# A change to a kernel

A Trainium2 kernel in Tile. Each change is traced through the code before it is run; then its result is given, and at the end why.

## The inputs

From the reference program:

~~~python
D_MODEL = 1024
BATCH = 1
SEQ = 4096
DEPTH = 1
D_MIX = D_MODEL
ATT_HEADS = 8
ATT_HEAD_DIM = 64
ATT_WIDTH = ATT_HEADS * ATT_HEAD_DIM
KV_LATENT = 128
IDX_HEADS = 8
IDX_DIM = 32
TOPK_MAX = 256
Q_BLOCK = 128
SSM_WIDTH = D_MIX - ATT_WIDTH
GROUP_CH = 16
N_GROUPS = SSM_WIDTH // GROUP_CH
STATE = 64
DT_MIN = 0.001
DT_MAX = 0.1
LN_EPS = 1e-5
RMS_EPS = 1e-6
DEEPNORM_ALPHA = (2 * DEPTH) ** 0.25
DEEPNORM_BETA = (8 * DEPTH) ** -0.25
SPLITS = (ATT_WIDTH, KV_LATENT, IDX_HEADS * IDX_DIM, IDX_DIM, IDX_HEADS, ATT_WIDTH, SSM_WIDTH, SSM_WIDTH)
D_IN = sum(SPLITS)
kernel_name = 'hymba_dsa_s5_deepnorm_trunk'
_drawn_inputs = setup_inputs
def setup_inputs(seed: int = 0) -> dict:
    key = jax.random.key(seed)
    ks = jax.random.split(key, 19)
    f = jnp.float32
    L = DEPTH
    nrm = jax.random.normal
    x = nrm(ks[0], (BATCH, SEQ, D_MODEL), f)
    w_in = nrm(ks[1], (L, D_MODEL, D_IN), f) * (D_MODEL ** -0.5)
    kv_norm_g = 1.0 + 0.1 * nrm(ks[2], (L, KV_LATENT), f)
    w_uk = nrm(ks[3], (L, ATT_HEADS, KV_LATENT, ATT_HEAD_DIM), f) * (KV_LATENT ** -0.5)
    w_uv = nrm(ks[4], (L, ATT_HEADS, KV_LATENT, ATT_HEAD_DIM), f) * (KV_LATENT ** -0.5) * DEEPNORM_BETA
    log_dt = jax.random.uniform(ks[5], (L, N_GROUPS), f, minval=math.log(DT_MIN), maxval=math.log(DT_MAX))
    n = jnp.arange(STATE, dtype=f)
    a_re = -0.5 + 0.01 * nrm(ks[6], (L, N_GROUPS, STATE), f)
    a_im = jnp.pi * n + 0.01 * nrm(ks[7], (L, N_GROUPS, STATE), f)
    b_re = nrm(ks[8], (L, N_GROUPS, STATE, GROUP_CH), f) * ((2 * GROUP_CH) ** -0.5)
    b_im = nrm(ks[9], (L, N_GROUPS, STATE, GROUP_CH), f) * ((2 * GROUP_CH) ** -0.5)
    c_re = nrm(ks[10], (L, N_GROUPS, GROUP_CH, STATE), f) * ((2 * STATE) ** -0.5)
    c_im = nrm(ks[11], (L, N_GROUPS, GROUP_CH, STATE), f) * ((2 * STATE) ** -0.5)
    d_skip = nrm(ks[12], (L, N_GROUPS, GROUP_CH), f)
    w_glu = nrm(ks[13], (L, SSM_WIDTH, 2 * SSM_WIDTH), f) * (SSM_WIDTH ** -0.5)
    b_glu = 0.01 * nrm(ks[14], (L, 2 * SSM_WIDTH), f)
    w_out = nrm(ks[15], (L, D_MIX, D_MODEL), f) * (D_MIX ** -0.5) * DEEPNORM_BETA
    ln_g = 1.0 + 0.1 * nrm(ks[16], (L, D_MODEL), f)
    ln_b = 0.01 * nrm(ks[17], (L, D_MODEL), f)
    return {'x': x, 'w_in': w_in, 'kv_norm_g': kv_norm_g, 'w_uk': w_uk, 'w_uv': w_uv,
            'log_dt': log_dt, 'a_re': a_re, 'a_im': a_im, 'b_re': b_re, 'b_im': b_im,
            'c_re': c_re, 'c_im': c_im, 'd_skip': d_skip, 'w_glu': w_glu, 'b_glu': b_glu,
            'w_out': w_out, 'ln_g': ln_g, 'ln_b': ln_b}
def setup_inputs(seed=0):
    import zlib
    import numpy as np
    out = dict(_drawn_inputs(seed))
    spreads = {}
    factors = {'kv_norm_g': 8.0,
     'w_uk': 3.473,
     'w_uv': 2.896,
     'log_dt': 64.0,
     'a_re': 64.0,
     'a_im': 64.0,
     'b_re': 64.0,
     'b_im': 64.0,
     'c_re': 64.0,
     'c_im': 64.0,
     'b_glu': 64.0,
     'ln_b': 5.794}
    for name, (base, spread) in spreads.items():
        noise = np.random.default_rng([zlib.crc32(name.encode()), seed]).standard_normal(out[name].shape)
        drawn = base * np.exp(spread * noise) if base else spread * noise
        out[name] = __import__('jax').numpy.asarray(drawn.astype(out[name].dtype))
    for name, factor in factors.items():
        out[name] = (out[name] * factor).astype(out[name].dtype)
    return out
~~~

## The kernel

This version passes the check below. Parts that the changes do not touch are left out, as marked.

~~~python
import math
from contextlib import ExitStack
import concourse.bass as bass
import concourse.tile as tile
from concourse import mybir
from concourse._compat import with_exitstack
from concourse.masks import make_identity
import concourse._compat as _compat
def _quiet(name, *args, **kwargs):
    pass
_compat.warn_once_per_call_stack = _quiet
_compat.log.warn_once_per_call_stack = _quiet
bass.log.warn_once_per_call_stack = _quiet
FT = mybir.dt.float32
FR = mybir.dt.float32r
BF = mybir.dt.bfloat16
I32 = mybir.dt.int32
AF = mybir.ActivationFunctionType
OP = mybir.AluOpType
AX = mybir.AxisListType
PSUM = bass.MemoryType.PSUM
DRAM = bass.MemoryType.DRAM
P = 128
S = 4096
D = 1024
KD = D // P
NT = S // P
C = 512
NCH = S // C
HEADS = 8
HD = 64
NSEL = 256
G = 32
GC = 16
ST = 64
L = 8
NK = S // L
BIG = 2.0 ** 100
OUTSIDE = -2.0 ** 90
SPARE = -2.0 ** 95
# ... lines 41 to 43 left out
AIM = NSEL - 4.5
# ... lines 45 to 47 left out
OFF_Q, OFF_CKV, OFF_QI, OFF_KW, OFF_GA, OFF_U, OFF_GS = 0, 512, 640, 896, 936, 1448, 1960
# ... lines 49 to 53 left out
def ft(ap):
    return ap.bitcast(FT)
# ... lines 56 to 61 left out
):
    nc = tc.nc
    PE, DVE, ACT, POOL, SP = nc.tensor, nc.vector, nc.scalar, nc.gpsimd, nc.sync
    consts = ctx.enter_context(tc.tile_pool(name="consts", bufs=1))
    dram = ctx.enter_context(tc.tile_pool(name="dram", bufs=1, space=DRAM))
    def split(hi, lo, src, scale=1.0):
        ACT.activation(hi, src, AF.Copy, scale=scale)
        if scale == 1.0:
            DVE.tensor_tensor(lo, src, ft(hi), op=OP.subtract)
        else:
            DVE.scalar_tensor_tensor(lo, src, scale, ft(hi), op0=OP.mult, op1=OP.subtract)
    def mm3(ps, lh, ll, rh, rl, first, last):
        PE.matmul(ps, lh, rh, start=first, stop=False)
        PE.matmul(ps, lh, rl, start=False, stop=False)
        PE.matmul(ps, ll, rh, start=False, stop=last)
    ident = consts.tile([P, P], FT, name="ident")
    make_identity(nc, ident)
    ones = consts.tile([P, P], FT, name="ones")
# ... lines 80 to 82 left out
    POOL.affine_select(out=capm, in_=capm, pattern=[[-1, P]], compare_op=OP.is_ge, fill=OUTSIDE, base=0,
                       channel_multiplier=1)
    kvg = consts.tile([P, 1], FT, name="kvg")
    SP.dma_start(kvg, kv_g[0].rearrange("(p o) -> p o", o=1))
    epsr = consts.tile([P, 1], FT, name="epsr")
    DVE.memset(epsr, RMS_EPS)
    bigc = consts.tile([P, 1], FT, name="bigc")
    DVE.memset(bigc, BIG)
    epsl = consts.tile([P, 1], FT, name="epsl")
    DVE.memset(epsl, LN_EPS)
    qT_d = dram.tile([512, S], FT, name="qT_d")
    ga_d = dram.tile([512, S], FT, name="ga_d")
    gs_d = dram.tile([512, S], FT, name="gs_d")
    u_d = dram.tile([512, L, NK], FT, name="u_d")
    y_d = dram.tile([512, L, NK], FT, name="y_d")
    c_d = dram.tile([P, S], FT, name="c_d")
    pk_d = dram.tile([G, P, NPK], FT, name="pk_d")
    w_d = dram.tile([22, P, 2, KD, P], FT, name="w_d")
    qs_d = dram.tile([NT // 2, P, HEADS, 2 * P], FT, name="qs_d")
    mask_d = dram.tile([S, S], BF, name="mask_d")
    v_d = dram.tile([HEADS, P, NT, P], FT, name="v_d")
    k_d = dram.tile([HEADS, P, S], FT, name="k_d")
    o_d = dram.tile([HEADS, P, S], FT, name="o_d")
    w_v = w_in[0].rearrange("(k p) e -> p k e", p=P)
    x_v = x[0].rearrange("(a p) d -> p a d", p=P)
# ... lines 108 to 124 stand in the diff
    spare = one.tile([P, 8], FT, name="spare")
    DVE.memset(spare, SPARE)
    neg1 = one.tile([P, 1], FT, name="neg1")
    DVE.memset(neg1, -1.0)
    half1 = one.tile([P, 1], FT, name="half1")
    DVE.memset(half1, 0.5)
    zc = one.tile([P, NT], FT, name="zc")
    gc = one.tile([P, NT], FT, name="gc")
    ic = one.tile([P, NT], FT, name="ic")
    fl = one.tile([P, NT], FT, name="fl")
    sdl = one.tile([P, NT], FT, name="sdl")
    DVE.memset(fl, 0.0)
    DVE.memset(sdl, 1.0)
    with ExitStack() as ph:
# ... lines 139 to 142 left out
        POOL.iota(n_, pattern=[[P, NT]], base=1, channel_multiplier=1, allow_small_or_imprecise_dtypes=True)
        DVE.tensor_scalar(n_, n_, float(NSEL + 1), None, op0=OP.max)
        DVE.reciprocal(p_, n_)
        DVE.tensor_scalar(p_, p_, AIM, None, op0=OP.mult)
        DVE.tensor_scalar(q_, p_, -1.0, 1.0, op0=OP.mult, op1=OP.add)
        DVE.tensor_tensor(q_, p_, q_, op=OP.min)
        ACT.activation(t_, q_, AF.Ln)
        ACT.activation(t_, t_, AF.Sqrt, scale=-2.0)
        DVE.tensor_scalar(q_, t_, 0.04481, 0.99229, op0=OP.mult, op1=OP.add)
        DVE.tensor_tensor(q_, q_, t_, op=OP.mult)
        DVE.tensor_scalar(q_, q_, 1.0, None, op0=OP.add)
        DVE.reciprocal(q_, q_)
        DVE.tensor_scalar(a_, t_, 0.27061, 2.30753, op0=OP.mult, op1=OP.add)
        DVE.tensor_tensor(a_, a_, q_, op=OP.mult)
        DVE.tensor_tensor(zc, t_, a_, op=OP.subtract)
        DVE.tensor_scalar(m_, p_, 0.5, -2.0, op0=OP.is_gt, op1=OP.mult)
        DVE.tensor_scalar(m_, m_, 1.0, None, op0=OP.add)
        DVE.tensor_tensor(zc, zc, m_, op=OP.mult)
        DVE.tensor_tensor(a_, zc, zc, op=OP.mult)
        ACT.activation(a_, a_, AF.Exp, scale=-0.5)
        DVE.scalar_tensor_tensor(ic, a_, 1.0 / math.sqrt(2 * math.pi), n_, op0=OP.mult, op1=OP.mult)
        DVE.reciprocal(gc, ic)
    def score(i, dst, tie):
        W = P * (i + 1)
        a = i % 2
        qst = wk.tile([P, HEADS, P], FR, name="qst")
        POOL.dma_start(qst, qs_d[i // 2, :, :, a * P:(a + 1) * P])
        for s0 in range(0, W, 1024):
            n = min(1024, W - s0)
            for h in range(HEADS):
                r = wk.tile([P, 1024], FT, name="relu", bufs=4)
                for q0 in range(0, n, C):
                    m = min(C, n - q0)
                    nn = (m + 255) // 256 * 256
                    pi = psi.tile([P, C], FT, name="ps_i")
                    PE.matmul(pi[:, :nn], qst[:, h, :], kst[:, s0 + q0:s0 + q0 + nn], start=True, stop=True)
                    ACT.activation(r[:, q0:q0 + m], pi[:, :m], AF.Relu)
                o = dst[:, s0:s0 + n]
# ... lines 181 to 188 stand in the diff
        SP.dma_start(mask_d[i * P:(i + 1) * P, :W], m[:, :W])
    def causal_only(i):
        W = P * (i + 1)
        m = wk.tile([P, S + 16], BF, name="m", bufs=1)
        if W > P:
            DVE.memset(m[:, :W - P], 0.0)
        DVE.tensor_scalar(m[:, W - P:W], capm, 0.0, BIG, op0=OP.is_lt, op1=OP.mult)
        store_mask(i, m)
    def buffers(group):
        per = 2 if P * (group[-1] + 1) <= S // 2 else 1
        out = []
        for k, i in enumerate(group):
            if k % per == 0:
                b = wk.tile([P, S + 16], FT, name="acc", bufs=4)
# ... lines 203 to 283 stand in the diff
        for i, v in zip(group, xs):
            score(i, v, False)
        def count(dst, thr, op):
            for k, i in enumerate(group):
                W = P * (i + 1)
                junk = wk.tile([P, S], mybir.dt.uint8, name="junk_d", bufs=1)
                t = thr if isinstance(thr, float) else thr[:, k:k + 1]
                DVE.tensor_scalar(junk[:, :W], xs[k][:, :W], t, None, op0=op, op1=OP.add,
                                  accum_out=dst[:, k:k + 1])
        cnt = wk.tile([P, 4], FT, name="s_1")[:, :n]
        ints = wk.tile([P, 5, 4], I32, name="ints")
        key, flip, cand, fb, upd = (ints[:, r, :n] for r in range(5))
        DVE.memset(key, 0)
        count(cnt, 0.0, OP.is_ge)
        DVE.tensor_scalar(flip, cnt, NSEL - 0.5, -1.0, op0=OP.is_lt, op1=OP.mult)
        for b in range(30, -1, -1):
            DVE.tensor_scalar(cand, key, 1 << b, None, op0=OP.bitwise_or)
            DVE.tensor_tensor(fb, cand, flip, op=OP.bitwise_xor)
            count(cnt, ft(fb), OP.is_ge)
            DVE.tensor_scalar(upd, cnt, NSEL - 0.5, None, op0=OP.is_ge)
            DVE.copy_predicated(key, upd, cand)
        DVE.tensor_tensor(fb, key, flip, op=OP.bitwise_xor)
        thr = ft(fb)
        count(cnt, thr, OP.is_gt)
        DVE.tensor_scalar(cnt, cnt, -1.0, float(NSEL), op0=OP.mult, op1=OP.add)
        for k, i in enumerate(group):
            W = P * (i + 1)
            v = xs[k][:, :W]
            eq = wk.tile([P, S], mybir.dt.uint8, name="junk_d", bufs=1)[:, :W]
            m = wk.tile([P, S + 16], BF, name="m", bufs=1)
            cum = m.bitcast(mybir.dt.int16)[:, :W]
            DVE.tensor_scalar(eq, v, thr[:, k:k + 1], None, op0=OP.is_equal)
            DVE.tensor_tensor_scan(cum, eq, eq, 0.0, op0=OP.add, op1=OP.max)
            DVE.scalar_tensor_tensor(eq, cum, cnt[:, k:k + 1], eq, op0=OP.is_le, op1=OP.mult)
            DVE.scalar_tensor_tensor(m[:, :W], v, thr[:, k:k + 1], eq, op0=OP.is_gt, op1=OP.add)
            DVE.tensor_scalar(m[:, :W], m[:, :W], 0.5, BIG, op0=OP.is_lt, op1=OP.mult)
            store_mask(i, m)
    with ExitStack() as ph:
        xp = ph.enter_context(tc.tile_pool(name="p_x", bufs=1))
        wp = ph.enter_context(tc.tile_pool(name="p_w", bufs=2))
        sm = ph.enter_context(tc.tile_pool(name="p_s", bufs=1))
        pst = ph.enter_context(tc.tile_pool(name="p_t", bufs=4, space=PSUM))
        selh = sm.tile([P, 4, P], FR, name="selh")
        sell = sm.tile([P, 4, P], FR, name="sell")
        kselh = sm.tile([P, P], FR, name="kselh")
        ksell = sm.tile([P, P], FR, name="ksell")
        for t in (selh, sell, kselh, ksell):
            DVE.memset(ft(t), 0.0)
        for h in range(4):
            for r in range(4):
                dst = selh if r < 2 else sell
                DVE.tensor_copy(dst[:, h, 32 * r:32 * r + 32], ident[:, 32 * h:32 * h + 32])
# ... lines 336 to 367 stand in the diff
                if n == "kk":
                    cf = sm.tile([P, C], FT, name="sq")
                    SP.dma_start(cf, c_d[:, cs])
                    ch = sm.tile([P, C], FR, name="qh")
                    cl = sm.tile([P, C], FR, name="ql")
                    split(ch, cl, cf)
                    for h in range(HEADS):
                        ps = pst.tile([P, C], FT, name="ps_x")
                        mm3(ps, w[:, 0, h, :], w[:, 1, h, :], ch, cl, True, True)
                        kt = sm.tile([P, C], FT, name="st", bufs=3).bitcast(FR)
                        ACT.activation(kt, ps, AF.Copy)
                        DVE.tensor_tensor(kt[64:128], ps[64:128], ft(kt[64:128]), op=OP.subtract)
                        SP.dma_start(k_d[h, :, cs], ft(kt))
                    continue
                if n == "vv":
                    for a in range(4):
                        bs = slice(a * P, (a + 1) * P)
                        ps = pst.tile([P, HEADS, HD], FT, name="ps_x")
                        mm3(ps, ch[:, bs], cl[:, bs], w[:, 0, :, 0:HD], w[:, 1, :, 0:HD], True, True)
                        for r in range(2):
                            hs = slice(4 * r, 4 * r + 4)
                            st = sm.tile([P, 4, P], FT, name="st", bufs=3).bitcast(FR)
                            split(st[:, :, 0:HD], st[:, :, HD:P], ps[:, hs])
                            SP.dma_start(v_d[hs, :, 4 * c + a, :].rearrange("h p v -> p h v"), ft(st))
# ... lines 392 to 398 stand in the diff
                    split(qh, ql, ps, 32 ** -0.5)
                    for h in range(4):
                        p2 = pst.tile([P, C], FT, name="ps_x")
                        PE.matmul(p2, selh[:, h, :], qh, start=True, stop=False)
                        PE.matmul(p2, sell[:, h, :], ql, start=False, stop=True)
                        st = sm.tile([P, C], FT, name="st", bufs=3)
                        ACT.activation(st, p2, AF.Copy)
                        SP.dma_start(qs_d[2 * c:2 * c + 2, :, 4 * j + h, :].rearrange("a p t -> p a t"),
                                     st.rearrange("p (a t) -> p a t", a=2))
                elif n == "kw":
                    kwf = sm.tile([P, C], FT, name="st", bufs=3)
                    DVE.tensor_copy(kwf, ps)
                    kh = sm.tile([P, C], FR, name="qh")
                    kl = sm.tile([P, C], FR, name="ql")
                    split(kh, kl, ps)
                    p2 = pst.tile([P, C], FT, name="ps_x")
                    PE.matmul(p2, kselh, kh, start=True, stop=False)
                    PE.matmul(p2, ksell, kl, start=False, stop=True)
                    ACT.activation(kst[:, cs], p2, AF.Copy)
                    p2 = pst.tile([P, C], FT, name="ps_x")
                    for a in range(4):
                        PE.transpose(p2[:, a * P:(a + 1) * P], kwf[:, a * P:(a + 1) * P], ident)
                    ACT.activation(wi[:, 4 * c:4 * c + 4, :], p2.rearrange("p (a b) -> p a b", a=4)[:, :, 32:40],
                                   AF.Copy, scale=HEADS ** -0.5)
                elif n == "ckv":
                    craw = sm.tile([P, C], FT, name="st", bufs=3)
                    ACT.activation(craw, ps, AF.Copy)
# ... lines 426 to 435 stand in the diff
                    rows = slice(j * P, (j + 1) * P)
                    if n == "u":
                        ACT.activation(st.rearrange("p (t k) -> p t k", t=L),
                                       ps.rearrange("p (k t) -> p t k", t=L), AF.Copy)
                        SP.dma_start(u_d[rows, :, c * C // L:(c + 1) * C // L],
                                     st.rearrange("p (t k) -> p t k", t=L))
                        continue
                    if n == "q":
                        ACT.activation(st, ps, AF.Copy, scale=-HD ** -0.5)
                    else:
                        ACT.activation(st, ps, AF.Silu)
                    dst = {"q": qT_d, "ga": ga_d, "gs": gs_d}[n]
                    SP.dma_start(dst[rows, cs], st)
        def parameters():
            room = [wk.tile([P, S + 16], FT, name="acc", bufs=4) for _ in range(2)]
            at = [0, 0]
            def new(*shape, dtype=FT, parts=P):
                n = math.prod(shape)
                r = 0 if at[0] + n <= S else 1
                v = room[r][:parts, at[r]:at[r] + n]
                at[r] += n
                assert at[r] <= S
                if dtype != FT:
                    v = v.bitcast(dtype)
                if len(shape) == 2:
                    v = v.rearrange("p (a b) -> p a b", a=shape[0])
                if len(shape) == 3:
                    v = v.rearrange("p (a b c) -> p a b c", a=shape[0], b=shape[1])
                return v
# ... lines 465 to 475 left out
                ps = pst.tile([P, C], FT, name="ps_x")
# ... lines 477 to 519 left out
            p1, p2, p3 = 6.28125, 1.9340515136718750e-3, 1.2556659146019e-06
# ... lines 521 to 590 left out
            DVE.tensor_tensor(t6, Br, bc(fi), op=OP.mult)
            DVE.tensor_tensor(col("BBs"), col("BBs"), t6, op=OP.subtract)
            cnat = new(2, 2, ST)
            for j in range(4):
                g8 = slice(8 * j, 8 * j + 8)
                for dst, src in ((cnat[:, 0, 0], c_re), (cnat[:, 0, 1], c_im), (cnat[:, 1, 0], c_im),
                                 (cnat[:, 1, 1], c_re)):
                    SP.dma_start(dst, src[0, g8].rearrange("g c p -> (g c) p"))
                for v, dst in enumerate((col("Cn"), col("Cs"))):
                    ps = pst.tile([P, C], FT, name="ps_x")
                    PE.transpose(ps[:, :P], cnat[:, v].rearrange("p a b -> p (a b)"), ident)
                    o, i_ = dst[:, g8], ps[:, :P].rearrange("p (g c) -> p g c", g=8)
                    if v == 0:
                        DVE.tensor_scalar(o, i_, nsgn, None, op0=OP.mult)
# ... lines 605 to 621 stand in the diff
    DVE.memset(lost, 0.0)
    for i in range(2, NT):
        DVE.tensor_scalar(lost[:, i:i + 1], fl[:, i:i + 1], -1.0 / BIG, float(P * (i + 1) - NSEL), op0=OP.mult,
                          op1=OP.add)
    DVE.tensor_tensor(lost, lost, lost, op=OP.mult)
    DVE.tensor_scalar(sdl, sdl, 2.0 ** -70, None, op0=OP.is_lt)
    DVE.tensor_tensor(lost, lost, sdl, op=OP.add)
    DVE.tensor_scalar(lost, lost, 0.0625, None, op0=OP.is_gt)
    DVE.tensor_reduce(lo1, lost, axis=AX.X, op=OP.add)
    pl = psi.tile([P, C], FT, name="ps_i")
    PE.matmul(pl[:1, :1], lo1, ones[:, 0:1], start=True, stop=True)
    DVE.tensor_copy(lo2, pl[:1, :1])
    n_lost = nc.values_load(lo2[:1, :1], min_val=0, max_val=P * NT)
    with tc.If(n_lost != 0):
        for g in GROUPS:
            select_any(g)
    idxs.close()
    dens = ctx.enter_context(tc.tile_pool(name="dens", bufs=1))
    den = dens.tile([P, NT, HEADS], FT, name="den")
    GH = 2
    NB = G // GH
    s5p = ctx.enter_context(ExitStack())
    s5o = s5p.enter_context(tc.tile_pool(name="s_o", bufs=1, side="right"))
    mt = s5p.enter_context(tc.tile_pool(name="s_m", bufs=2, side="right"))
    ps5 = s5p.enter_context(tc.tile_pool(name="s_5", bufs=1, space=PSUM, side="right"))
    mcol = s5o.tile([P, L], FT, name="mcol")
    DVE.tensor_reduce(mcol, ident.rearrange("p (c t) -> p t c", t=L), axis=AX.X, op=OP.add)
    jm = s5o.tile([P, P], FT, name="jm")
    DVE.tensor_copy(jm[:, 0:64], ident[:, 64:128])
    DVE.tensor_copy(jm[:, 64:128], ident[:, 0:64])
    class Batch:
        def __init__(self, b):
            self.b = b
            self.pk = mt.tile([P, GH, NPK], FT, name="pk")
            SP.dma_start(self.pk, pk_d[b * GH:(b + 1) * GH].rearrange("g p k -> p g k"))
            self.U = mt.tile([P, GH, NK], FT, name="U")
            SP.dma_start(self.U, self.rows(u_d))
            self.M1 = s5o.tile([P, GH, GC, L], FT, name="M1")
            self.CA = s5o.tile([P, GH, GC, L + 1], FT, name="CA")
            self.RM = mt.tile([P, GH, P], FT, name="RM")
            self.Tz = mt.tile([P, GH, P], FT, name="Tz")
            self.X = mt.tile([P, GH, NK + 1], FT, name="X")
            POOL.memset(self.X[:, :, 0:1], 0.0)
            tt = POOL.tensor_tensor
            for dst, u, pu, v, pv, n, op in ((self.M1, "BB", "PRr", "BBs", "PIr", L, OP.add),
                                             (self.CA, "Cn", "PR", "Cs", "PI", L + 1, OP.subtract)):
                shape = [P, GH, GC, n]
# ... lines 669 to 678 left out
            shape = [P, GH, P]
# ... lines 680 to 699 left out
        def kernels(self):
# ... lines 701 to 714 left out
            shape = [P, GH, P]
            POOL.tensor_tensor(t9, ident[:, None, :].to_broadcast(shape), self.col("D").to_broadcast(shape),
                               op=OP.mult)
# ... lines 718 to 729 left out
        def blocks(self):
# ... lines 731 to 736 left out
            for k, first in rounds:
                d = 1 << k
                n = (P - first) // (2 * d) + 1
                new, old = (slice(f, f + (n - 1) * 2 * d + 1, 2 * d) for f in (first, first - d))
                shape = [P, 2, GH, n]
# ... lines 742 to 770 left out
    def all_steps():
        batches = [Batch(0), Batch(1)]
        before = None
        for b in range(NB):
# ... lines 775 to 779 left out
            if before:
                for step in before:
                    yield step
                    for _ in range(S5_GAPS[1]):
                        yield None
                if b + 1 < NB:
                    batches.append(Batch(b + 1))
                for _ in range(S5_GAPS[2]):
                    yield None
            before = second
        for _ in range(S5_GAPS[2]):
            yield None
        for step in before:
            yield step
            for _ in range(S5_GAPS[1]):
                yield None
    S5_GAPS = (2, 1, 20)
    s5_steps = all_steps()
    wg = []
    PW, LEAD, HOLD, AHEAD, MB, SC = 1024, 5, 2, 3, 12, 16
    PE_E, DVE_E, ACT_E = (mybir.EngineType.PE, mybir.EngineType.DVE, mybir.EngineType.Activation)
    with ExitStack() as ph:
        kp = ph.enter_context(tc.tile_pool(name="a_h", bufs=5))
        qp = ph.enter_context(tc.tile_pool(name="a_q", bufs=2))
        wk = ph.enter_context(tc.tile_pool(name="a_k", bufs=2))
        ps_s = ph.enter_context(tc.tile_pool(name="a_s", bufs=3, space=PSUM))
        ps_t = ph.enter_context(tc.tile_pool(name="a_t", bufs=3, space=PSUM))
        ps_o = ph.enter_context(tc.tile_pool(name="a_o", bufs=1, space=PSUM))
        KT, V, Q = {}, {}, {}
        def load_kv(h, k):
            KT[h, k] = kp.tile([P, 1024], FR, name="KT")
            POOL.dma_start(KT[h, k], k_d[h, :, k * 1024:(k + 1) * 1024])
            V[h, k] = kp.tile([P, 8, P], FR, name="V")
            POOL.dma_start(V[h, k], v_d[h, :, 8 * k:8 * k + 8, :])
# ... lines 814 to 822 left out
        class Pair:
# ... lines 824 to 830 left out
            def start(self, a, k):
                W, i, s0 = self.W[a], 2 * self.j + a, k * C
# ... lines 833 to 842 left out
            def score(self, a, k):
                h, j, W = self.h, self.j, self.W[a]
                if k * C % PW == 0:
                    self.start(a, k)
                mx = self.mx[:, a]
                QH, QL = Q[h, j // 4]
                qs = slice((j % 4) * 256 + a * P, (j % 4) * 256 + (a + 1) * P)
                s0 = k * C
                n = min(C, W - s0)
                nn = (n + 255) // 256 * 256
                ps = ps_s.tile([P, C], FT, name="ps_s")
                kk = KT[h, s0 // 1024][:, s0 % 1024:s0 % 1024 + nn]
                PE.matmul(ps[:, :nn], QH[:, qs], kk, start=True, stop=False)
                PE.matmul(ps[:, :nn], QL[:, qs], kk, start=False, stop=True)
                o = slice(s0 % PW, s0 % PW + n)
                DVE.tensor_tensor_reduce(self.sc[a][-1][:, o], ps[:, :n], self.mb[a][:, o], 1.0, TOP, OP.add, OP.min,
                                         mx[:, k:k + 1])
                nch = self.nch[a]
                if k == nch - 1:
                    nm = mx[:, 0:1]
                    if nch > 1:
                        nm = mx[:, 8:9]
                        DVE.tensor_reduce(nm, mx[:, :nch], axis=AX.X, op=OP.min)
                    self.exps[a] = [(nm, r, e0) for r, e0 in enumerate(range(0, W, PW))]
# ... lines 867 to 884 left out
                pl_ = wk.tile([P, 2, 256], FR, name="pl", bufs=4)
# ... lines 886 to 907 left out
        waiting = []
# ... lines 909 to 911 left out
        def exp_next(force=False):
            if waiting and (force or waiting[0][0] <= done):
                _, p, a = waiting.pop(0)
                p.exp(a)
        def score_next():
# ... lines 917 to 928 left out
            if k == p.nch[a] - 1:
                waiting.extend((done + HOLD, p, a) for _ in p.exps[a])
        def glu_weights():
# ... lines 932 to 934 left out
            wgp = ctx.enter_context(tc.tile_pool(name="g_w", bufs=1, side="right", reuse_waits="tile"))
            wgh = wgp.tile([P, 4, D], FR, name="wgh")
            wgl = wgp.tile([P, 4, D], FR, name="wgl")
            with tc.tile_pool(name="g_s", bufs=1, side="right", reuse_waits="tile") as st:
# ... lines 939 to 947 left out
        for n, p in enumerate(pairs):
            following = ends[min(n + 2, len(pairs))] - ends[n + 1]
            values += [(p, b, ends[n + 1] + LEAD + following * b // p.nb) for b in range(0, p.nb, 2)]
        with tc.manual_schedule(engines={PE_E, DVE_E, ACT_E}):
            for n in range(-AHEAD, len(values)):
                if n + AHEAD < len(values):
                    p, b, want = values[n + AHEAD]
                    more = False
# ... lines 956 to 978 left out
    with ExitStack() as ph:
        H = C // 2
        NH = S // H
        pool = lambda name, bufs: ph.enter_context(tc.tile_pool(name=name, bufs=bufs, reuse_waits="tile"))
        wk, wp, ld = pool("o_k", 2), pool("o_w", 1), pool("o_l", 1)
# ... lines 984 to 990 left out
        M = {}
# ... lines 992 to 1003 left out
            gs = wk.tile([P, 4, H], FT, name="gs")
            SP.dma_start(gs, gs_d[:, cs].rearrange("(e p) t -> p e t", p=P))
            ga = wk.tile([P, 4, H], FT, name="ga")
# ... lines 1007 to 1041 left out
                xs = wk.tile([P, D], FT, name="xs")
# ... lines 1043 to 1053 left out
                mv = wk.tile([P, 2], FT, name="mv")
# ... lines 1055 to 1076 left out
                    ws = wk.tile([P, D], FT, name="xs")
# ... lines 1078 to 1088 left out
def kernel(**inputs):
# ... lines 1090 to 1096 left out
    for name in _INS:
        a = _np.ascontiguousarray(inputs[name])
        arrays[f"in_{name}_dram"] = a
        args.append(nc.dram_tensor(f"in_{name}_dram", a.shape, _mybir.dt.from_np(a.dtype), kind="ExternalInput").ap())
    for i, (shape, dtype) in enumerate(_OUTS):
        dt = _mybir.dt.from_np(_np.dtype(dtype))
        args.append(nc.dram_tensor(f"out_{i}_dram", shape, dt, kind="ExternalOutput").ap())
# ... lines 1104 to 1108 left out
~~~

## The check

Each version is built for the chip and then run in the instruction-level simulator with its race detector on. The run must end, and the outputs must be finite and agree with the reference within bounds. A version can fail by a data race, a semaphore race, a deadlock, NaN or inf, wrong values, a read of memory that it has not written, or a refusal by the build. The simulator fills memory that was never written with NaN and refuses most reads of bytes that still belong to an earlier tile. Tile gives a tile its slot at its first write; tiles of one tag take their slots in the order in which the code first writes them, while other ready work may be reordered; a deadlock over slots is found when the kernel is built. The race detector takes semaphore waits and drains, with what follows from them, as order. Queue order serves between TensorE's matmuls and transposes, except in the row-tile case below; on another engine it does not order a compute instruction's write after an earlier compute instruction's read, whatever the distance. It also counts as data races, when nothing orders them, two engines on one PSUM bank and 32-partition quadrant, reads included; two matmuls from different row tiles of one tiling mode into one bank and quadrant; and two Pool instructions in which different Q7 cores both read or both write the same 16 partitions, the cores being counted from each operand's start partition. A wait on an engine's compute instruction covers its earlier compute instructions. Most reads of SBUF or PSUM bytes last written under another tensor's name are refused, padding included.

## Change 1, to the kernel above

~~~diff
--- before.py
+++ after.py
@@ -108,17 +108,20 @@
     COLS = ([("kw", 0, OFF_KW), ("qi", 0, OFF_QI), ("qi", 1, OFF_QI + P), ("ckv", 0, OFF_CKV)]
             + [("u", j, OFF_U + P * j) for j in range(4)] + [("q", j, OFF_Q + P * j) for j in range(4)]
             + [("ga", j, OFF_GA + P * j) for j in range(4)] + [("gs", j, OFF_GS + P * j) for j in range(4)] + [("kk", 0, 0), ("vv", 0, 0)])
-    GROUPS = [[i, i + 1] for i in range(2, 16, 2)] + [[i] for i in range(16, NT)]
+    GROUPS = [[i, i + 1] for i in range(2, NT, 2)]
     ORDER = GROUPS[:7] + GROUPS[:6:-1]
+    SB, XB, KB, EARLY = 4, 4, 9, 2
+    PEN = 2048
     PAT = "DA"
+    PPEN = range(0, 0)
     idxs = ctx.enter_context(ExitStack())
     one = idxs.enter_context(tc.tile_pool(name="i_one", bufs=1))
     wk = idxs.enter_context(tc.tile_pool(name="i_wk", bufs=2))
     psi = idxs.enter_context(tc.tile_pool(name="i_ps", bufs=4, space=PSUM))
     kst = one.tile([P, S], FR, name="kst")
     wi = one.tile([P, NT, HEADS], FT, name="wi")
-    tieb = one.tile([P, S], BF, name="tieb")
-    POOL.iota(tieb, pattern=[[1, S]], base=0, channel_multiplier=0, allow_small_or_imprecise_dtypes=True)
+    tieb = one.tile([P, S // 8], FT, name="tieb")
+    POOL.iota(tieb, pattern=[[8, S // 8]], base=0, channel_multiplier=0, allow_small_or_imprecise_dtypes=True)
     DVE.tensor_scalar(tieb, tieb, -TIE, None, op0=OP.mult)
     slot = one.tile([P, 8], FT, name="slot")
     POOL.iota(slot, pattern=[[1, 8]], base=0, channel_multiplier=0, allow_small_or_imprecise_dtypes=True)
@@ -181,8 +184,11 @@
                 if h == 0 and not tie:
                     DVE.tensor_scalar(o, r[:, :n], wi[:, i, h:h + 1], None, op0=OP.mult)
                 else:
-                    DVE.scalar_tensor_tensor(o, r[:, :n], wi[:, i, h:h + 1], tieb[:, s0:s0 + n] if h == 0 else o,
-                                             op0=OP.mult, op1=OP.add)
+                    more, r = o, r[:, :n]
+                    if h == 0:
+                        o, r = (q.rearrange("p (a b) -> p a b", b=8) for q in (o, r))
+                        more = tieb[:, s0 // 8:(s0 + n) // 8, None].to_broadcast([P, n // 8, 8])
+                    DVE.scalar_tensor_tensor(o, r, wi[:, i, h:h + 1], more, op0=OP.mult, op1=OP.add)
         DVE.tensor_tensor(dst[:, W - P:W], dst[:, W - P:W], capm, op=OP.min)
     def store_mask(i, m):
         W = P * (i + 1)
@@ -203,81 +209,97 @@
             o = (k % per) * (S // 2 + 8)
             out.append(b[:, o:o + P * (i + 1) + 8])
         return out
-    def select(i, v):
-        W = P * (i + 1)
-        score(i, v, True)
-        def new(name, k=1):
-            return wk.tile([P, k], FT, name=name, bufs=6)
-        st, mv = new("s_st", 6), new("s_mv", 2)
-        DVE.bn_stats(st, v[:, :min(C, P * i)])
-        DVE.bn_aggr(mv, st)
+    def select(group):
+        n, i0 = len(group), group[0]
+        tiles = [(k, i, v, P * (i + 1)) for (k, i), v in zip(enumerate(group), buffers(group))]
+        def new(name, *shape):
+            return wk.tile([P, *shape], FT, name=f"{name}{n}", bufs=SB)
         tt, ts = POOL.tensor_tensor, POOL.tensor_scalar
-        sd = sdl[:, i:i + 1]
-        z, gr, ir = (q[:, i:i + 1] for q in (zc, gc, ic))
-        tt(sd, mv[:, 1:2], half1, op=OP.pow)
-        AB, T, M, X = new("s_ab", 4), new("s_t", 2), new("s_m", 6), new("s_x", 4)
-        d, e, f, m = new("s_d", 2), new("s_e"), new("s_f"), new("s_n")
-        th, ct = T[:, 0:1], T[:, 1:2]
-        two = [P, 2, 2]
-        M2, X2 = (q.rearrange("p (a b) -> p a b", b=2) for q in (M, X))
-        T2 = T[:, None, :].to_broadcast(two)
-        ts(th, z, sd, mv[:, 0:1], op0=OP.mult, op1=OP.add)
+        st, mv = new("s_st", n, 6), new("s_mv", n, 2)
+        for k, i, v, W in tiles:
+            score(i, v, True)
+            DVE.bn_stats(st[:, k], v[:, :min(C, P * i)])
+            DVE.bn_aggr(mv[:, k], st[:, k])
+        sd, z, gr, ir = (q[:, i0:i0 + n] for q in (sdl, zc, gc, ic))
+        tt(sd, mv[:, :, 1], half1.to_broadcast([P, n]), op=OP.pow)
+        AB, T, M, X = new("s_ab", 2, 2, n), new("s_t", 2, n), new("s_m", 3, n), new("s_x", 2, 2, n)
+        d, e, f, m = new("s_d", 2, n), new("s_e", n), new("s_f", n), new("s_n", n)
+        th, ct = T[:, 0], T[:, 1]
+        four = [P, 2, 2, n]
+        T4 = T[:, None].to_broadcast(four)
+        M4, N4 = (M[:, r:r + 2, None, :].to_broadcast(four) for r in range(2))
+        tt(th, z, sd, op=OP.mult)
+        tt(th, th, mv[:, :, 0], op=OP.add)
+        engines = [PAT[i % len(PAT)] for i in group]
         for it in range(ROUNDS):
-            if PAT[i % len(PAT)] == "A":
-                junk = wk.tile([P, S], mybir.dt.int8, name="junk_a", bufs=1)
-                ACT.activation(junk[:, :W], v[:, :W], AF.Sign, scale=-1.0, bias=th, accum_out=ct)
-                ts(ct, ct, -(W - 2 * AIM), -0.5, op0=OP.add, op1=OP.mult)
-            else:
-                junk = wk.tile([P, S], mybir.dt.uint8, name="junk_d", bufs=1)
-                DVE.tensor_scalar(junk[:, :W], v[:, :W], th, None, op0=OP.is_ge, op1=OP.add, accum_out=ct)
-                ts(ct, ct, -AIM, None, op0=OP.add)
-            ts(M[:, 0:2], ct.to_broadcast([P, 2]), 4.0, None, op0=OP.is_ge)
-            ts(M[:, 2:4], ct.to_broadcast([P, 2]), 4.0, None, op0=OP.is_lt)
+            for (k, i, v, W), eng in zip(tiles, engines):
+                if eng == "A":
+                    junk = wk.tile([P, S], mybir.dt.int8, name="junk_a", bufs=1)
+                    ACT.activation(junk[:, :W], v[:, :W], AF.Sign, scale=-1.0, bias=th[:, k:k + 1],
+                                   accum_out=ct[:, k:k + 1])
+                    ts(ct[:, k:k + 1], ct[:, k:k + 1], -(W - 2 * AIM), -0.5, op0=OP.add, op1=OP.mult)
+                else:
+                    junk = wk.tile([P, S], mybir.dt.uint8, name="junk_d", bufs=1)
+                    DVE.tensor_scalar(junk[:, :W], v[:, :W], th[:, k:k + 1], None, op0=OP.is_ge, op1=OP.add,
+                                      accum_out=ct[:, k:k + 1])
+                    ts(ct[:, k:k + 1], ct[:, k:k + 1], -AIM, None, op0=OP.add)
+            ts(M[:, 0], ct, 4.0, None, op0=OP.is_ge)
+            ts(M[:, 1], ct, 4.0, None, op0=OP.is_lt)
             if it == 0:
                 tt(e, sd, gr, op=OP.mult)
-                ts(f, ct, e, 4.0, op0=OP.mult, op1=OP.mult)
+                tt(f, ct, e, op=OP.mult)
+                ts(f, f, 4.0, None, op0=OP.mult)
                 tt(f, f, th, op=OP.add)
-                ts(e, ct, 4.0, 0.4, op0=OP.is_ge, op1=OP.mult)
-                ts(e, e, -0.2, None, op0=OP.add)
-                ts(AB[:, 0:1], e, sd, f, op0=OP.mult, op1=OP.add)
+                ts(e, M[:, 0], 0.4, -0.2, op0=OP.mult, op1=OP.add)
+                tt(m, e, sd, op=OP.mult)
+                tt(AB[:, 0, 0], m, f, op=OP.add)
                 tt(e, e, ir, op=OP.mult)
                 ts(f, ct, -3.0, None, op0=OP.mult)
-                tt(AB[:, 1:2], f, e, op=OP.subtract)
-                POOL.tensor_copy(AB[:, 2:4], AB[:, 0:2])
-            ts(M[:, 4:6], ct.to_broadcast([P, 2]), 4.0, None, op0=OP.is_ge)
-            tt(X2, T2, M2[:, 0:2], op=OP.mult)
-            tt(AB, AB, M[:, 2:6], op=OP.mult)
+                tt(AB[:, 0, 1], f, e, op=OP.subtract)
+                POOL.tensor_copy(AB[:, 1], AB[:, 0])
+            ts(M[:, 2], ct, 4.0, None, op0=OP.is_ge)
+            tt(X, T4, M4, op=OP.mult)
+            tt(AB, AB, N4, op=OP.mult)
             tt(AB, AB, X, op=OP.add)
             if it == ROUNDS - 1:
                 break
-            tt(d, AB[:, 0:2], AB[:, 2:4], op=OP.subtract)
-            tt(e, d[:, 1:2], neg1, op=OP.pow)
-            ts(e, e, AB[:, 1:2], 0.04, op0=OP.mult, op1=OP.max)
-            ts(e, e, 0.96, d[:, 0:1], op0=OP.min, op1=OP.mult)
-            tt(th, AB[:, 0:1], e, op=OP.subtract)
+            tt(d, AB[:, 0], AB[:, 1], op=OP.subtract)
+            tt(e, d[:, 1], neg1.to_broadcast([P, n]), op=OP.pow)
+            tt(e, e, AB[:, 0, 1], op=OP.mult)
+            ts(e, e, 0.04, 0.96, op0=OP.max, op1=OP.min)
+            tt(e, e, d[:, 0], op=OP.mult)
+            tt(th, AB[:, 0, 0], e, op=OP.subtract)
             if it == 1:
-                ts(e, AB[:, 2:3], 0.0, None, op0=OP.is_gt)
-                ts(m, AB[:, 0:1], 0.0, e, op0=OP.is_lt, op1=OP.mult)
+                ts(e, AB[:, 1, 0], 0.0, None, op0=OP.is_gt)
+                ts(m, AB[:, 0, 0], 0.0, None, op0=OP.is_lt)
+                tt(m, m, e, op=OP.mult)
                 ts(m, m, -1.0, 1.0, op0=OP.mult, op1=OP.add)
                 tt(th, th, m, op=OP.mult)
             if it == 2:
-                ts(m, AB[:, 2:3], 0.0, None, op0=OP.is_equal)
+                ts(m, AB[:, 1, 0], 0.0, None, op0=OP.is_equal)
                 ts(e, m, -1.0, 1.0, op0=OP.mult, op1=OP.add)
                 ts(m, m, -TIE * 8192, None, op0=OP.mult)
-                ts(th, th, e, m, op0=OP.mult, op1=OP.add)
-        ts(e, AB[:, 3:4], -1.0, NSEL - AIM, op0=OP.mult, op1=OP.add)
-        mk = wk.tile([P, S + 16], BF, name="m", bufs=1)
-        top = new("s_top", 8)
-        tm = wk.tile([P, 8], I32, name="s_tm")
-        DVE.tensor_scalar(mk[:, :W], v[:, :W], AB[:, 2:3], -BIG, op0=OP.is_ge, op1=OP.mult)
-        POOL.tensor_tensor(v[:, :W], v[:, :W], mk[:, :W], op=OP.add)
-        POOL.memset(v[:, W:W + 8], SPARE)
-        DVE.max(top, v[:, :W])
-        DVE.tensor_scalar(tm, slot, e, None, op0=OP.is_ge)
-        DVE.copy_predicated(top, tm, spare)
-        DVE.match_replace(out=mk[:, :W + 8], in_to_replace=top, in_values=v[:, :W + 8], imm_value=-BIG)
-        ACT.activation(mk[:, :W], mk[:, :W], AF.Relu, bias=bigc, accum_out=fl[:, i:i + 1])
-        store_mask(i, mk)
+                tt(th, th, e, op=OP.mult)
+                tt(th, th, m, op=OP.add)
+        ts(e, AB[:, 1, 1], -1.0, NSEL - AIM, op0=OP.mult, op1=OP.add)
+        for k, i, v, W in tiles:
+            mk = wk.tile([P, S + 16], BF, name="m", bufs=1)
+            top = wk.tile([P, 8], FT, name="s_top", bufs=6)
+            tm = wk.tile([P, 8], I32, name="s_tm")
+            eng = POOL if i in PPEN else DVE
+            for c0 in range(0, W, PEN):
+                c1 = min(c0 + PEN, W)
+                if c0 == 0 or i in PPEN:
+                    c2 = c1 if i in PPEN else W
+                    eng.tensor_scalar(mk[:, c0:c2], v[:, c0:c2], AB[:, 1, 0, k:k + 1], -BIG, op0=OP.is_ge, op1=OP.mult)
+                POOL.tensor_tensor(v[:, c0:c1], v[:, c0:c1], mk[:, c0:c1], op=OP.add)
+            POOL.memset(v[:, W:W + 8], SPARE)
+            DVE.max(top, v[:, :W])
+            DVE.tensor_scalar(tm, slot, e[:, k:k + 1], None, op0=OP.is_ge)
+            DVE.copy_predicated(top, tm, spare)
+            DVE.match_replace(out=mk[:, :W + 8], in_to_replace=top, in_values=v[:, :W + 8], imm_value=-BIG)
+            ACT.activation(mk[:, :W], mk[:, :W], AF.Relu, bias=bigc, accum_out=fl[:, i:i + 1])
+            store_mask(i, mk)
     def select_any(group):
         n = len(group)
         xs = buffers(group)
@@ -336,32 +358,39 @@
         for r in range(4):
             dst = kselh if r % 2 == 0 else ksell
             DVE.tensor_copy(dst[:, 32 * r:32 * r + 32], ident[:, 0:32])
-        def sweep(c, cols):
+        WLO = POOL
+        X = {}
+        def prepare(c):
+            X[c] = []
+            for k in range(KD):
+                xs = xp.tile([P, 4, P], FT, name="xs", bufs=XB)
+                SP.dma_start(xs, x_v[:, 4 * c:4 * c + 4, k * P:(k + 1) * P])
+                ps = pst.tile([P, 4, P], FT, name="ps_x")
+                for a in range(4):
+                    PE.transpose(ps[:, a, :], xs[:, a, :], ident)
+                xk = xp.tile([P, 2, C], FR, name="xk", bufs=KB)
+                split(xk[:, 0], xk[:, 1], ps.rearrange("p a t -> p (a t)"))
+                X[c].append(xk)
+        def sweep(c, cols, following):
             cs = slice(c * C, (c + 1) * C)
-            xh = xp.tile([P, KD, C], FR, name="xh")
-            xl = xp.tile([P, KD, C], FR, name="xl")
-            for a in range(4):
-                xs = xp.tile([P, D], FT, name="xs", bufs=2)
-                SP.dma_start(xs, x_v[:, 4 * c + a, :])
-                for k in range(0, KD, 4):
-                    ps = pst.tile([P, 4, P], FT, name="ps_x")
-                    for e in range(4):
-                        PE.transpose(ps[:, e, :], xs[:, (k + e) * P:(k + e + 1) * P], ident)
-                    split(xh[:, k:k + 4, a * P:(a + 1) * P], xl[:, k:k + 4, a * P:(a + 1) * P], ps)
+            xc = X[c]
             for e in cols:
                 n, j, off = COLS[e]
+                if e == cols[-EARLY] and following is not None:
+                    prepare(following)
                 w = wp.tile([P, 2, KD, P], FR, name="w")
                 if c == 0:
-                    wst = xp.tile([P, D], FT, name="xs", bufs=2).rearrange("p (k e) -> p k e", k=KD)
-                    if n == "kk":
-                        for r in range(2):
-                            SP.dma_start(wst[:, :, r * HD:(r + 1) * HD], w_uk[0].rearrange("h c d -> c h d"))
-                    elif n == "vv":
-                        for r in range(2):
-                            SP.dma_start(wst[:, :, r * HD:(r + 1) * HD], w_uv[0].rearrange("h c d -> c h d"))
-                    else:
-                        SP.dma_start(wst, w_v[:, :, off:off + P])
-                    split(w[:, 0], w[:, 1], wst)
+                    for k0 in range(0, KD, 4):
+                        ks = slice(k0, k0 + 4)
+                        wst = xp.tile([P, 4, P], FT, name="xs", bufs=XB)
+                        if n in ("kk", "vv"):
+                            src = (w_uk if n == "kk" else w_uv)[0].rearrange("h c d -> c h d")
+                            for r in range(2):
+                                SP.dma_start(wst[:, :, r * HD:(r + 1) * HD], src[:, ks])
+                        else:
+                            SP.dma_start(wst, w_v[:, ks, off:off + P])
+                        ACT.activation(w[:, 0, ks], wst, AF.Copy)
+                        WLO.tensor_tensor(w[:, 1, ks], wst, ft(w[:, 0, ks]), op=OP.subtract)
                     SP.dma_start(w_d[e], ft(w))
                 else:
                     POOL.dma_start(w, w_d[e])
@@ -392,7 +421,7 @@
                     continue
                 ps = pst.tile([P, C], FT, name="ps_x")
                 for k in range(KD):
-                    mm3(ps, w[:, 0, k, :], w[:, 1, k, :], xh[:, k, :], xl[:, k, :], k == 0, k == KD - 1)
+                    mm3(ps, w[:, 0, k, :], w[:, 1, k, :], xc[k][:, 0], xc[k][:, 1], k == 0, k == KD - 1)
                 if n == "qi":
                     qh = sm.tile([P, C], FR, name="qh")
                     ql = sm.tile([P, C], FR, name="ql")
@@ -426,10 +455,17 @@
                     sq = sm.tile([P, C], FT, name="sq")
                     ACT.activation(sq, ps, AF.Square)
                     p2 = pst.tile([P, C], FT, name="ps_x")
-                    PE.matmul(p2, ones, sq, start=True, stop=True)
-                    ACT.activation(sq, p2, AF.Sqrt, scale=1.0 / P, bias=epsr)
-                    DVE.reciprocal(sq, sq)
-                    DVE.scalar_tensor_tensor(craw, craw, kvg, sq, op0=OP.mult, op1=OP.mult)
+                    for a in range(4):
+                        PE.matmul(p2[:, a:a + 1], sq[:, a * P:(a + 1) * P], ones[:, 0:1], start=True, stop=True)
+                    rn = sm.tile([P, 4], FT, name="rn")
+                    ACT.activation(rn, p2[:, 0:4], AF.Sqrt, scale=1.0 / P, bias=epsr)
+                    DVE.reciprocal(rn, rn)
+                    dg = sm.tile([P, 4, P], FT, name="sq")
+                    for a in range(4):
+                        POOL.tensor_scalar(dg[:, a, :], ident, rn[:, a:a + 1], None, op0=OP.mult)
+                    p2 = pst.tile([P, C], FT, name="ps_x")
+                    PE.matmul(p2, ones, dg.rearrange("p a b -> p (a b)"), start=True, stop=True)
+                    DVE.scalar_tensor_tensor(craw, craw, kvg, p2, op0=OP.mult, op1=OP.mult)
                     SP.dma_start(c_d[:, cs], craw)
                 else:
                     st = sm.tile([P, C], FT, name="st", bufs=3)
@@ -605,17 +641,18 @@
                     else:
                         DVE.tensor_copy(o, i_)
             SP.dma_start(pk_d.rearrange("g p k -> p g k"), pack)
+        prepare(0)
         for c in range(NCH):
-            sweep(c, range(4))
+            sweep(c, range(4), c + 1 if c + 1 < NCH else None)
             if c == 1:
                 parameters()
         causal_only(0)
         causal_only(1)
         for g in ORDER:
-            for i, v in zip(g, buffers(g)):
-                select(i, v)
+            select(g)
+        prepare(0)
         for c in range(NCH):
-            sweep(c, range(4, len(COLS)))
+            sweep(c, range(4, len(COLS)), c + 1 if c + 1 < NCH else None)
     lost = one.tile([P, NT], FT, name="lost")
     lo1 = one.tile([P, 1], FT, name="lo1")
     lo2 = one.tile([1, 1], I32, name="lo2")
~~~

### Trace

1. Inventory of the diff, in order.
- Constants: `GROUPS` becomes pairs `[i, i + 1]` up to NT. New are `SB, XB, KB, EARLY = 4, 4, 9, 2`, `PEN` and the empty `PPEN`. `tieb` goes from bf16 [P, 4096] to fp32 [P, 512].
- `score`: the h == 0 tie term is read as a [P, n // 8, 8] broadcast.
- `select(group)`: the small statistics are held for a pair. New tags are `s_*2` with bufs 4; `s_top`, `s_tm`, `m`, `junk_a` and `junk_d` stay.
- `prepare(c)`: tags `xs` (4 slots of 2 KiB), `ps_x` (4 PSUM slots) and `xk` (9 slots of 4 KiB). It replaces `xh`, `xl` and the old `xs`.
- `sweep`: it calls `prepare(following)` inside the column loop. `wst` is halved and shares tag `xs`; the low part of `w` is written by POOL.
- Matmul operands become `xc[k][:, 0]` and `xc[k][:, 1]`.
- `ckv`: column sums go to [P, 4] in PSUM, then `rn`, a diagonal `dg`, and one matmul with `ones`.
- Drivers: `prepare(0)` before each set of sweeps, and `select(g)`.

2. `GROUPS` and `buffers`. The pair [2, 3] has per = 2, so one `acc` tile. [14, 15] gives 128·16 = 2048, still per = 2. [16, 17] has per = 1, so two `acc` tiles out of 4. [30, 31] also takes two. `ORDER` is the first 7 groups, then `GROUPS[:6:-1]`, that is index 14 down to 7, so all 15 groups appear once. Nothing is lost here.

3. Is the tie operand legal? n is a multiple of 128, so n // 8 is whole. `tieb[:, s0 // 8:(s0 + n) // 8, None]` is [P, n/8, 1], and `to_broadcast` gives inner step 0. At s0 = 3072 and n = 1024 it reads columns 384 to 511, the last ones. `o` and `r` are rebound only within one h. Neighbours in a group of 8 now share a tie term, which is a numerical matter only.

4. Algebra of `select`. `M[:, 0]` is ge, `M[:, 1]` lt and `M[:, 2]` ge. `M4` covers rows 0 and 1, `N4` rows 1 and 2. X is T·(ge, lt) and AB keeps (lt, ge), which matches the old `M2[:, 0:2]` and `M[:, 2:6]`. `AB[:, 0, 0]` is the old column 0, `AB[:, 1, 0]` column 2 and `AB[:, 1, 1]` column 3. At it == 0 both halves of AB are written before use. `e = M[:, 0]*0.4 - 0.2` equals the old pair of lines. GpSimd operands are all in SBUF, so the ban on PSUM from the Trainium skill's PSUM page is kept.

5. Mask loop. With `PPEN` empty, c0 = 0 writes `mk[:, 0:W]` on DVE. POOL then adds [0, 2048) and [2048, W). For W = 4096 the second trip reads what DVE wrote at c0 = 0. `mk[:, W:W + 8]` is an output of `match_replace`, written before anything reads it.

6. Space. The `xp` pool was 16 + 16 + 2·4 = 40 KiB and is now 4·2 + 9·4 = 44 KiB. `tieb` falls from 8 to 2 KiB. The net is about 2 KiB less apart from small tiles, so no new space refusal appears.

7. `ckv`. `sq` is [P, 512]; `sq[:, a*128:(a+1)*128]` as stationary with `ones[:, 0:1]` moving gives [128, 1] sums over channels, one per token. The four groups share a bank on disjoint columns and each is one complete matmul, so clearing bits loses no partial sum. `dg` reuses tag `sq` after the matmuls read it. `ones.T @ dg` spreads each token's factor over all partitions. DVE has one PSUM tensor input. The result is correct.

8. `prepare` against its slots, c = 0. `prepare(0)` takes 8 `xk` slots of 9. `sweep(0, range(4), 1)`: `cols[-EARLY]` is `range(4)[-2]` = 2, so columns 0 (`kw`) and 1 (`qi`) are traced first, then `prepare(1)`, then columns 2 (`qi`) and 3 (`ckv`). Do columns 2 and 3 still need X[0]? Yes: both reach `mm3(ps, ..., xc[k][:, 0], xc[k][:, 1], ...)`. All 8 tiles of X[0] stay live until column 3's matmuls.

9. Slot count of `prepare(1)`. k = 0 takes `ps_x`, and its split takes the ninth `xk` slot; that `ps_x` is then free. k = 1 transposes into a `ps_x`, but `split(xk[:, 0], ...)` needs X[0][0] released, which needs column 3's k = 0 matmuls. So k = 1's `ps_x` stays held. k = 2, 3 and 4 fill the other three slots of `bufs=4`. k = 5's transposes have no `ps_x`.

10. Can column 2 pass ahead? Its `ps = pst.tile([P, C], FT, name="ps_x")` is the same tag and is first written in code after `prepare(1)`'s k = 5, 6 and 7. Tiles of one tag are first written in code order, so column 2's accumulator waits for k = 7's. That closes the cycle: column 3's matmul follows column 2's and its own `ps_x`, these follow k = 5's `ps_x`, that needs k = 1's split, that needs X[0][0] freed, and that needs column 3's matmul. Reordering other ready work does not help. Tag `xs` blocks too: column 2's `wst` comes after `prepare(1)`'s k = 7 `xs`, whose slot needs earlier transposes.

11. Second sweeps. `cols[-2]` is `kk` and `cols[-1]` is `vv`; both `continue` before `xc` is read. There X[c] can be released by the columns before, so 9 slots are enough. The EARLY placement fits these sweeps and not the four-column ones.

12. POOL write of `w[:, 1, ks]`. It reads `wst` and ACT's `w[:, 0, ks]`, all SBUF tiles that Tile orders. The DMA to `w_d` follows both halves. No fault.

13. Weighing. No operand or space refusal was found in the printed lines. The cycle of steps 8 to 10 arises at the first sweep on every schedule, and it is found when the kernel is built, before any value or race could matter. The forecast is a deadlock over the `xk` and `ps_x` slots in `sweep(0, range(4), 1)`.

Verdict before the run: it deadlocks (chance of passing: 6 in 100).

### Result

The version deadlocked.

~~~text
DeadlockException: Deadlock detected!
Tile xk_405 (needed by I-406, InstActivation from kernel.py::68) is waiting for a slot of tag 'xk' (without tag= or offset=, a tile's tag is its name) of pool 'p_x' (bufs=9); all of that tag's slots are held by xk_201, xk_211, xk_221, xk_231, xk_241, xk_251, xk_261, xk_271, xk_395.
Tile ps_x_440 (needed by I-441, InstMatmult from kernel.py::370) is waiting for a slot of tag 'ps_x' (without tag= or offset=, a tile's tag is its name) of pool 'p_t' (bufs=4); all of that tag's slots are held by ps_x_400, ps_x_410, ps_x_420, ps_x_430.
Tile w_587 (needed by I-588, InstDMACopy from kernel.py::396) is waiting for a slot of tag 'w' (without tag= or offset=, a tile's tag is its name) of pool 'p_w' (bufs=2); all of that tag's slots are held by w_468, w_531.
Tile xs_695 (needed by I-696, InstDMACopy from kernel.py::367) is waiting for a slot of tag 'xs' (without tag= or offset=, a tile's tag is its name) of pool 'p_x' (bufs=4); all of that tag's slots are held by xs_438, xs_448, xs_458, xs_685.
If the tiles on a line above must be live at the same time, raise bufs= for their tag or give some of them another tag.
  line 1141, in kernel: with _tile.TileContext(nc, schedule_with_timeline_sim=True) as tc:
~~~

## Trying a fix

Steps 8 to 10 found it: `xk_405` is k = 1 of `prepare(1)`; `xk_201` to `xk_271` are X[0], `xk_395` is k = 0. `ps_x_440` is k = 5, behind `ps_x_400` to `ps_x_430`. The four-column sweeps need `prepare` after the `ckv` products.

~~~diff
--- before.py
+++ after.py
@@ -377,5 +377,5 @@
             for e in cols:
                 n, j, off = COLS[e]
-                if e == cols[-EARLY] and following is not None:
+                if n == "kk" and e == cols[-EARLY] and following is not None:
                     prepare(following)
                 w = wp.tile([P, 2, KD, P], FR, name="w")
@@ -423,4 +423,6 @@
                 for k in range(KD):
                     mm3(ps, w[:, 0, k, :], w[:, 1, k, :], xc[k][:, 0], xc[k][:, 1], k == 0, k == KD - 1)
+                if n == "ckv" and following is not None:
+                    prepare(following)
                 if n == "qi":
                     qh = sm.tile([P, C], FR, name="qh")
~~~

The last readers of X[c] now stand before `prepare(following)` in both sets of sweeps, so its tiles can be released in turn. The `ckv` accumulator keeps one `ps_x` slot and leaves three to rotate; its readers need nothing from the preparation. No tile or byte is added. The remaining risk is a fault in the left-out lines or in the regrouped selection that the deadlock hid, chiefly shifted rounding or a race. Chance of passing: 83 in 100.

The patched version passed the check.

The patched version passed with the same `bufs`, which bears out that the four-column sweeps deadlocked because `prepare(following)` stood ahead of the last `mm3` calls that read X[c]. The pass does not show that this place is the only one that works. The patch cures the fault: only the first sweeps' call moves, and the ninth slot stays. Given up is preparing before columns 2 and 3 of those sweeps. A call after `sweep` in the driver loop would likely serve too. It was not run on a chip, and the two hunks were not tested apart.

## Why change 1 failed

The deciding rule comes from the check's text: tiles of one tag are first written in the order in which the code writes them. Other ready work may move, but column 2's accumulator may not take a `ps_x` slot before the stalled preparation's tiles.

The kernel before change 1 wrote `xh` and `xl` at the start of each sweep, behind the previous sweep's readers, so no live reader of the old tiles stood later in the code.

On a chip. The build stops while the instructions are being ordered, so no program exists and nothing reaches a chip.

The trace in hindsight. The trace reached the real cause. Steps 8 to 10 decided it, and their count of the `xk` and `ps_x` slots holds.

Step 10 is false in "Tag `xs` blocks too: column 2's `wst` comes after". The `xs` slots held are `xs_438`, `xs_448`, `xs_458` and `xs_685`. The first three belong to k = 5, 6 and 7 of `prepare(1)`; the fourth slot was free to rotate, and the staging of columns 2 and 3 went through it. The waiting `xs_695` is later, likely in `prepare(2)`.

Step 11 is borne out: the patched version keeps `prepare` at `kk` in the second sweeps with `KB` = 9, and it builds and passes. No second fault showed.

To carry over. When a prefetch is moved ahead of the last readers of the current tiles, count the old tiles still live plus all the new ones against `bufs`. Then check whether the stalled prefetch holds slots of a tag, here `ps_x`, that those readers need next.
